# A change to a kernel

A Trainium2 kernel in Tile for eight cores. Each change is traced through the code before it is run; then its result is given, and at the end why.

## The inputs

From the reference program:

~~~python
D_MODEL = 2048
BATCH = 1
SEQ = 256
DEPTH = 1
CHUNK = 64
N_BRANCH = 4
BRANCH_WIDTH = D_MODEL // 2
POOL_WIDTH = BRANCH_WIDTH
POOL_WINDOWS = (2, 4, 8, 16)
POOL_GROUP = POOL_WIDTH // len(POOL_WINDOWS)
SSD_INNER = BRANCH_WIDTH
SSD_HEADDIM = 64
SSD_HEADS = SSD_INNER // SSD_HEADDIM
SSD_STATE = 128
SSD_GROUPS = 4
SSD_HPG = SSD_HEADS // SSD_GROUPS
SSD_CONV = 4
SSD_CONV_DIM = SSD_INNER + 2 * SSD_GROUPS * SSD_STATE
SSD_NORM_GROUPS = SSD_GROUPS
HGRN_KDIM = 128
HGRN_HEADS = BRANCH_WIDTH // HGRN_KDIM
HGRN_VDIM = BRANCH_WIDTH // HGRN_HEADS
HGRN_KEY_WIDTH = HGRN_HEADS * HGRN_KDIM
HGRN_VAL_WIDTH = HGRN_HEADS * HGRN_VDIM
MEM_TOKENS = 256
MEM_HEADS = 4
MEM_WIDTH = BRANCH_WIDTH
MEM_HEAD_DIM = MEM_WIDTH // MEM_HEADS
IN_SPLITS = (POOL_WIDTH, SSD_INNER, SSD_CONV_DIM, SSD_HEADS,
             HGRN_KEY_WIDTH, HGRN_KEY_WIDTH, HGRN_VAL_WIDTH, HGRN_VAL_WIDTH,
             MEM_WIDTH, N_BRANCH * D_MODEL)
IN_COLS = sum(IN_SPLITS)
N_EXPERTS = 64
~~~

The reference program's inputs, by name, type and shape, before any split over the cores:

~~~text
x: bfloat16 [1, 256, 2048]
mem: bfloat16 [1, 256, 2048]
w_in: bfloat16 [1, 2048, 17424]
conv_w: bfloat16 [1, 4, 2048]
conv_b: bfloat16 [1, 2048]
dt_bias: bfloat16 [1, 16]
a_log: bfloat16 [1, 16]
d_skip: bfloat16 [1, 16]
ssd_norm: bfloat16 [1, 1024]
pool_w: bfloat16 [1, 4, 256, 256]
pool_scale: bfloat16 [1, 1024]
hgrn_lb: bfloat16 [1, 1024]
hgrn_norm: bfloat16 [1, 128]
w_mem_kv: bfloat16 [1, 2048, 2048]
w_branch: bfloat16 [1, 4, 1024, 2048]
w_o: bfloat16 [1, 2048, 2048]
ln1_g: bfloat16 [1, 2048]
ln1_b: bfloat16 [1, 2048]
w_router: bfloat16 [1, 2048, 64]
router_bias: bfloat16 [1, 64]
w_exp_gate: bfloat16 [1, 64, 2048, 256]
w_exp_up: bfloat16 [1, 64, 2048, 256]
w_exp_down: bfloat16 [1, 64, 256, 2048]
w_sh_gate: bfloat16 [1, 2048, 256]
w_sh_up: bfloat16 [1, 2048, 256]
w_sh_down: bfloat16 [1, 256, 2048]
ln2_g: bfloat16 [1, 2048]
ln2_b: bfloat16 [1, 2048]
~~~

## The kernel

This version passes the check below. Parts that the changes do not touch are left out, as marked.

~~~python
import numpy as np
import concourse.bass as bass
from concourse import mybir
# ... lines 4 to 9 stand in the diff
AX = mybir.AxisListType
GROUPS = [list(range(8))]
CORES = ("core_a", "core_b", "hbm")
ALPHA = 2.0 ** 0.25
# ... lines 14 to 19 stand in the diff
        "w_branch": (None, None, None, CORES),
        "w_o": (None, CORES, None),
        "w_exp_gate": (None, CORES, None, None),
        "w_exp_up": (None, CORES, None, None),
        "w_exp_down": (None, CORES, None, None),
# ... lines 25 to 31 left out
def _consts(nc):
    c = {}
    eye = np.eye(128, dtype=np.float32)
    c["idb"] = nc.inline_tensor(_bf16(eye), name="c_idb")
    c["idh"] = nc.inline_tensor(eye.astype(np.float16), name="c_idh")
# ... lines 37 to 39 left out
    for m in LEVELS[1:]:
        same = (s // (2 * m)) == (t // (2 * m))
        masks.append(same & ((s // m) % 2 == 0) & ((t // m) % 2 == 1))
    masks.append(((s // 4) == (t // 4)) & (s <= t))
# ... lines 44 to 50 left out
    st = np.zeros((128, 2, 128), np.float32)
    st[:, 0, :] = (s < t)
    st[:, 1, :] = 1.0
    c["strict"] = nc.inline_tensor(_bf16(st), name="c_strict")
    A = np.zeros((4, 128, 2, 256), np.float32)
    for gi, w in enumerate((2, 4, 8, 16)):
# ... lines 57 to 63 left out
    io = np.broadcast_to(np.arange(CAP, dtype=np.float32)[None, :], (128, CAP)).copy()
    c["iota"] = nc.inline_tensor(io, name="c_iota")
    return c
def kernel(tc, ins, outs):
    nc = tc.nc
    C = _consts(nc)
    pid = nc.partition_id()
    V, S, G, T = nc.vector, nc.scalar, nc.gpsimd, nc.tensor
    out = outs[0][0]
    with tc.manual_schedule(engines={mybir.EngineType.PE}), tc.sbuf_pool(name="cst", bufs=1) as cp, tc.sbuf_pool(name="wts", bufs=12) as wp, \
            tc.sbuf_pool(name="act", bufs=1) as ap, \
            tc.psum_pool(name="pb", bufs=6) as pb, tc.psum_pool(name="pbig", bufs=2) as pbig:
        def bank(dt=F32, cols=512):
            return pb.tile([128, cols], dt, name="bank")
# ... lines 78 to 80 left out
        big = []
        def after(a, b, sync=True):
            tc.add_manual_dep(a.ins, b.ins.name,
                              mybir.DependencyInfo(mybir.DependencyClass.Sync if sync else mybir.DependencyClass.NoSync,
                                                   mybir.DependencyReason.DATA), reason="order")
        def bigload(out_, in_):
            ins_ = nc.sync.dma_start(out=out_, in_=in_)
            if len(big) >= INFLIGHT:
# ... lines 89 to 98 stand in the diff
        ZR = zb[:].unsqueeze(1).broadcast_to([128, 4, 128])
        def warm(n):
            jk = pbig.tile([128, 512], F32, name="py")
            for i in range(n):
                T.matmul(jk[:], zb[:], ZR, start=True, stop=True)
        idb = cp.tile([128, 128], BF, name="idb")
        nc.scalar.dma_start(out=idb[:], in_=C["idb"][:])
        x_sb = wslot()[:, 0:4096].rearrange("p (t d) -> p t d", t=2)
        xr = ins["x"][0].rearrange("(t p) d -> p t d", p=128)
        for h in range(2):
            bigload(x_sb[:, :, h * 1024:(h + 1) * 1024], xr[:, :, h * 1024:(h + 1) * 1024])
# ... lines 110 to 113 left out
        for i in range(4):
            w = wslot()
            wv = w[:].rearrange("p (k c) -> p k c", k=4)
            if i == 0:
                for hk in range(2):
                    bigload(wv[:, 2 * hk:2 * hk + 2], wir[:, 2 * hk:2 * hk + 2, bass.ds(col0, 1040)])
            else:
                bigload(wv, wir[:, i * 4:(i + 1) * 4, bass.ds(col0, 1040)])
            wA.append(wv)
        m_sb = wslot()[:, 0:4096].rearrange("p (t d) -> p t d", t=2)
        bigload(m_sb, ins["mem"][0].rearrange("(t p) d -> p t d", p=128))
        head = pid // 2
        wkr = ins["w_mem_kv"][0].rearrange("(k p) c -> p k c", p=128)
        w_k = load3(wkr[:, :, bass.ds(head * 256, 256)], 16)
        n_wv = len(big)
        w_v = load3(wkr[:, :, bass.ds(head * 256 + 1024, 256)], 16)
        w_q = load3(wir[:, :, bass.ds(head * 256 + 8208, 256)], 16)
        n_g0 = len(big)
        w_g = [load3(wir[:, :, bass.ds(pid * 256 + 9232 + n * 2048, 256)], 16) for n in range(4)]
        wr = cp.tile([128, 16, 64], BF, name="wr")
        bigload(wr[:], ins["w_router"][0].rearrange("(k p) c -> p k c", p=128))
        pws = wslot()
        pwt = pws[:, 0:2048].rearrange("p (g j c) -> p g j c", g=4, j=2)
        bigload(pwt.rearrange("p g j c -> p (g j) c"), ins["pool_w"][0].rearrange("g (j p) c -> p (g j) c", p=128))
# ... lines 138 to 144 stand in the diff
        w_b[0] = load3(wbr[:, 0:16, :], 16)
        w_o = load3(ins["w_o"][0].rearrange("(k p) c -> p k c", p=128), 2)
        def cload(name, shape, dt, src):
            t = cp.tile(shape, dt, name=name)
            G.dma_start(out=t[:], in_=src)
            return t
        prm = cp.tile([96, 128], BF, name="prm")
        V.memset(prm[:], 0.0)
        G.dma_start(out=prm[0:8, :], in_=ins["pool_scale"].rearrange("o (r p) -> (o r) p", p=128))
        G.dma_start(out=prm[8:24, :], in_=ins["ln1_g"].rearrange("o (r p) -> (o r) p", p=128))
        G.dma_start(out=prm[24:40, :], in_=ins["ln1_b"].rearrange("o (r p) -> (o r) p", p=128))
        G.dma_start(out=prm[40:56, :], in_=ins["ln2_g"].rearrange("o (r p) -> (o r) p", p=128))
        G.dma_start(out=prm[56:72, :], in_=ins["ln2_b"].rearrange("o (r p) -> (o r) p", p=128))
        G.dma_start(out=prm[72:80, :], in_=ins["ssd_norm"].rearrange("o (r p) -> (o r) p", p=128))
        cwr = ins["conv_w"][0]
        G.dma_start(out=prm[80:84, :], in_=cwr[:, bass.ds(pid * 128, 128)])
        G.dma_start(out=prm[84:88, :], in_=cwr[:, bass.ds(pid * 128 + 1024, 128)])
        G.dma_start(out=prm[88:89, :], in_=ins["conv_b"][:, bass.ds(pid * 128, 128)])
        G.dma_start(out=prm[89:90, :], in_=ins["conv_b"][:, bass.ds(pid * 128 + 1024, 128)])
        G.dma_start(out=prm[90:91, :], in_=ins["hgrn_norm"][:, :])
        idh = cload("idh", [128, 128], F16, C["idh"][:])
        f32c = cload("f32c", [128, 3, 128], F32, C["f32c"][:])
        U32, ONE32, NEG = f32c[:, 0, :], f32c[:, 1, :], f32c[:, 2, :]
        masks = cload("masks", [128, 6, 128], U8, C["masks"][:])
        strict = cload("strict", [128, 2, 128], BF, C["strict"][:])
        poolA = cload("poolA", [128, 2, 256], F16, C["poolA"][bass.ds(head, 1)].rearrange("o p t c -> p (o t) c"))
        iota = cload("iota", [128, CAP], F32, C["iota"][:])
        hp = cp.tile([128, 3, 2], BF, name="hp")
        G.dma_start(out=hp[:, 0, :], in_=ins["dt_bias"][0, bass.ds(pid * 2, 2)].partition_broadcast(128))
        G.dma_start(out=hp[:, 1, :], in_=ins["a_log"][0, bass.ds(pid * 2, 2)].partition_broadcast(128))
        dsk = cp.tile([128, 1], BF, name="dsk")
        for h in range(2):
            G.dma_start(out=dsk[h * 64:(h + 1) * 64, :],
                        in_=ins["d_skip"][0, bass.ds(pid * 2 + h, 1)].partition_broadcast(64))
        rb = cp.tile([32, 64], BF, name="rb")
        G.dma_start(out=rb[:], in_=ins["router_bias"][0, :].partition_broadcast(32))
        eps = cp.tile([128, 1], F32, name="eps")
        V.memset(eps[:], EPS)
        one = cp.tile([128, 1], F32, name="one")
        V.memset(one[:], 1.0)
        xT = ap.tile([128, 16, 256], BF, name="xT", tag="B0")
        mT = ap.tile([128, 16, 256], BF, name="mT", tag="B1")
        def sigm(dst, src):
            S.activation(dst, src, ACT.Exp, scale=-1.0)
            S.activation(dst, dst, ACT.Ln, bias=one[0:dst.shape[0], 0:1])
            S.activation(dst, dst, ACT.Exp, scale=-1.0)
        def transpose_in(src, dst, nb=4):
            for q in range(4):
                ps = bank(BF, 1024)
                pv = ps[:].rearrange("p (k t) -> p k t", k=4)
                for k in range(4):
                    for t in range(2):
                        T.transpose(pv[:, k, t * 128:(t + 1) * 128], src[:, t, (q * 4 + k) * 128:(q * 4 + k + 1) * 128], idb[:])
                if q % 2 == 0:
                    V.tensor_copy(dst[:, q * 4:q * 4 + 4, :], pv)
                else:
                    S.copy(dst[:, q * 4:q * 4 + 4, :], pv)
        accs = [bank() for _ in range(4)]
        dtpt = pbig.tile([128, 512], F32, name="py")
# ... lines 204 to 207 left out
        a_src = ap.tile([128, 8, 264], F16, name="a_src", tag="AS")
        a_rx = ap.tile([128, 8, 264], F16, name="a_rx", tag="AR")
        for i in range(4):
            if i == 3:
                prp = pbig.tile([128, 1024], BF, name="py")
                T.transpose(prp[:, 0:96], prm[:], idb[0:96, 0:96])
                par = cp.tile([128, 96], F32, name="par")
                V.tensor_copy(par[:], prp[:, 0:96])
                PSC, L1G, L1B, L2G, L2B, SSN = par[:, 0:8], par[:, 8:24], par[:, 24:40], par[:, 40:56], par[:, 56:72], par[:, 72:80]
                CWX, CWB, CBX, CBB, HGN = par[:, 80:84], par[:, 84:88], par[:, 88:89], par[:, 89:90], par[:, 90:91]
                ncb = cp.tile([128, 2], F32, name="ncb")
                V.tensor_scalar(ncb[:], par[:, 88:90], -1.0, None, ALU.mult)
                dg = ap.tile([128, 2, 4, 128], BF, name="dg", tag="h1")
                for j in (4, 5, 6, 7, 0, 1, 2, 3):
                    V.tensor_scalar(dg[:, j // 4, j % 4, :], idb[:], par[:, 80 + j:81 + j], None, ALU.mult)
            for k in range(4):
                kt = i * 4 + k
                last = kt == 15
                for ct in range(8):
                    T.matmul(accs[ct // 2][:, (ct % 2) * 256:(ct % 2) * 256 + 256], wA[i][:, k, ct * 128:(ct + 1) * 128],
                             xT[:, kt, :], start=False, stop=last, skip_group_check=True)
                for t in range(2):
                    T.matmul(dtp[:, t * 16:(t + 1) * 16], xT[:, kt, t * 128:(t + 1) * 128], wA[i][:, k, 1024:1040],
                             start=False, stop=last, skip_group_check=True)
        for b in range(4):
# ... lines 233 to 236 left out
            else:
                S.copy(o, i_)
        a_done = V.tensor_copy(a_src[:, :, 256:264].bitcast(F32).rearrange("p s (t h) -> p s t h", t=2),
                      dtp[:, 0:32].rearrange("p (t s h) -> p s t h", t=2, h=2))
        with tc.collective(replica_groups=GROUPS, shared_outs=[a_rx[:]], sems=1) as cc:
            n = cc.remote_dma_broadcast_einops(a_rx[:].bitcast(F32), a_src[:].bitcast(F32), remote_sem=cc.sems[0], rearrange="R p S f -> S p R f")
            cc.wait_inc(cc.sems[0], n, acquire=[a_rx[:]])
        after(big[n_wv], a_done)
        U_, Z_, XS_, BC_, Q_, F_, I_, GG_ = [a_rx[:, r, 0:256] for r in range(8)]
        dtr = a_rx[:, 3, 256:264].bitcast(F32).rearrange("p (t h) -> p t h", t=2)
        y03 = ap.tile([128, 2, 256], F16, name="y03")
        y12 = ap.tile([128, 2, 256], F16, name="y12")
# ... lines 249 to 255 left out
        V.tensor_copy(xh[:], xT[:, :, bass.ds((V.partition_id() % 2) * 128, 128)])
        kT = ap.tile([128, 2, 256], F16, name="kT", tag="KT")
        vm = ap.tile([128, 2, 256], F16, name="vm", tag="VM")
        qT = ap.tile([128, 2, 128], F16, name="qT", tag="qT")
        ps = bank()
# ... lines 261 to 263 left out
        S.copy(kT[:].rearrange("p c m -> p (c m)"), ps[:])
        cvb = []
        for j, src in ((1, BC_), (0, XS_)):
            ps = bank()
            for sh in range(4):
                T.matmul(ps[:, sh:256], dg[:, j, 3 - sh, :], src[:, 0:256 - sh], start=sh == 0, stop=sh == 3, skip_group_check=True)
            cvb.append(ps)
        cs = ap.tile([128, 2, 256], F32, name="cs", tag="EM")
        bch = ap.tile([128, 256], F16, name="bch", tag="bch")
        xsh = ap.tile([128, 256], F16, name="xsh")
        def conv_silu(j, dst):
# ... lines 275 to 277 left out
            return V.scalar_tensor_tensor(dst, cvb[j][:, 0:256], par[:, 89 - j:90 - j], cs[:, j, :], ALU.add, ALU.mult)
        bc_done = conv_silu(0, bch[:])
        after(big[n_g0 + 1], bc_done)
        bca = ap.tile([128, 8, 256], F16, name="bca", tag="BCA")
        with tc.collective(replica_groups=GROUPS, shared_outs=[bca[:]], sems=1) as cc:
            n = cc.remote_dma_broadcast_einops(bca[:], bch[:], remote_sem=cc.sems[0], repeat="R p f -> S p R f")
            cc.wait_inc(cc.sems[0], n, acquire=[bca[:]])
# ... lines 285 to 290 left out
        V.tensor_tensor_scan(bb[:], one[:, 0:1].broadcast_to([128, 256]), lf[:], 0.0, ALU.mult, ALU.add)
# ... lines 292 to 334 left out
        ps = bank(F16, 1024)
# ... lines 336 to 340 left out
        ps = bank()
# ... lines 342 to 345 left out
        ps = bank()
# ... lines 347 to 351 left out
        T.matmul(psc[:, 2:4], ONE32, ad[:, 0, :], start=True, stop=False)
# ... lines 353 to 360 left out
        pst = bank(F16, 1024)
        for t in range(2):
            T.transpose(pst[:, t * 128:(t + 1) * 128], xsh[:, t * 128:(t + 1) * 128], idh[:])
        pbv = psb[:].rearrange("p (h t c) -> p h t c", h=2, t=2)
        em = ap.tile([128, 2, 3, 128], F32, name="em", tag="EM")
        V.tensor_tensor(em[:, :, 0, :], pbv[:, :, 0, :], NEG.unsqueeze(1).broadcast_to([128, 2, 128]), ALU.add)
        V.tensor_tensor(em[:, :, 2, :], pbv[:, :, 1, :], NEG.unsqueeze(1).broadcast_to([128, 2, 128]), ALU.add)
# ... lines 368 to 371 left out
        xd = ap.tile([128, 2, 128], F16, name="xd")
        for t in range(2):
            for h in range(2):
                V.tensor_scalar(xd[:, t, h * 64:(h + 1) * 64], pst[:, t * 128 + h * 64:t * 128 + (h + 1) * 64],
                                dt_[:, t, h:h + 1], None, ALU.mult)
        ps = bank()
# ... lines 378 to 380 left out
        S.copy(qT[:].rearrange("p c m -> p (c m)"), ps[:, 0:256])
        qk = ap.tile([128, 6, 256], F16, name="qk", tag="QK")
        for j, m in enumerate(LEVELS):
            def hv(a, s):
                return a.rearrange("p (n s m) -> p n s m", s=2, m=m)[:, :, s, :]
            G.tensor_tensor(hv(qk[:, j, :], 1), hv(ee[:, j, :], 1), hv(qf[:], 1), ALU.mult)
# ... lines 387 to 389 left out
        att = ap.tile([128, 3, 128], F16, name="att")
        G.memset(att[:], 0.0)
        gl = ap.tile([128, 8, 256], F16, name="gl", tag="B5")
# ... lines 393 to 402 left out
        ps = bank()
        for c in range(2):
            T.matmul(ps[:, 0:256], qT[:, c, :], kT[:, c, :], start=c == 0, stop=c == 1)
        mx = ap.tile([128, 4], F32, name="mx")
        V.tensor_reduce(mx[:, 0:1], ps[:, 0:256], AX.X, ALU.max)
        V.tensor_scalar(mx[:, 1:2], mx[:, 0:1], -1.0 / 16.0, None, ALU.mult)
        pr = ap.tile([128, 256], F32, name="pr", tag="PRR")
        S.activation(pr[:], ps[:, 0:256], ACT.Exp, bias=mx[:, 1:2], scale=1.0 / 16.0, accum_out=mx[:, 2:3])
        V.reciprocal(mx[:, 3:4], mx[:, 2:3])
        prh = ap.tile([128, 256], F16, name="prh", tag="qT")
# ... lines 413 to 415 left out
        bT = ap.tile([128, 256], F16, name="bT")
        cT = ap.tile([128, 256], F16, name="cT")
        vh = V.partition_id() // 2
        V.tensor_copy(bT[:], bca[:, bass.ds(vh, 1), :].rearrange("p o f -> p (o f)"))
        V.tensor_copy(cT[:], bca[:, bass.ds(vh + 4, 1), :].rearrange("p o f -> p (o f)"))
        psg = bank()
        T.matmul(psg[:, 0:256], bT[:, 0:128], cT[:], start=True, stop=True)
        T.matmul(psg[:, 256:384], bT[:, 128:256], cT[:, 128:256], start=True, stop=True)
        mm = ap.tile([128, 2, 384], F16, name="mm", tag="PWX")
        for h in range(2):
            V.tensor_tensor(mm[:, h, :], em[:, h, :, :].rearrange("p b c -> p (b c)"), psg[:, 0:384], ALU.mult)
        def att_level(j):
# ... lines 428 to 434 left out
            V.copy_predicated(att[:, 0:3:2, :], masks[:, j - 1:j, :].broadcast_to([128, 2, 128]),
                              ph[:, 0:256].rearrange("p (t c) -> p t c", t=2))
        ps = bank(F16, 1024)
        for c in range(2):
            T.transpose(ps[:, c * 128:(c + 1) * 128], prh[:, c * 128:(c + 1) * 128], idh[:])
        pT = ap.tile([128, 2, 128], F16, name="pT")
        S.copy(pT[:].rearrange("p c m -> p (c m)"), ps[:, 0:256])
# ... lines 442 to 445 left out
        ps = bank()
        for c in range(2):
            for k in range(2):
                T.matmul(ps[:, c * 128:(c + 1) * 128], vm[:, k, c * 128:(c + 1) * 128], pT[:, k, :], start=k == 0, stop=k == 1)
        S.copy(y03[:, 1, :], ps[:, 0:256])
        ya = ap.tile([128, 8, 2, 256], F16, name="ya", tag="B2")
        yb = ap.tile([128, 8, 2, 256], F16, name="yb", tag="B3")
        def gather(dst, src):
            with tc.collective(replica_groups=GROUPS, shared_outs=[dst[:]], sems=1) as cc:
                n = cc.remote_dma_broadcast_einops(dst[:].rearrange("p r n t -> p r (n t)"), src[:].rearrange("p n t -> p (n t)"),
                                                   remote_sem=cc.sems[0], repeat="R p f -> S p R f")
                cc.wait_inc(cc.sems[0], n, acquire=[dst[:]])
# ... lines 458 to 460 left out
        for h, py in ((0, psy), (1, psy2)):
            o = py[h * 64:(h + 1) * 64, 0:256]
            T.matmul(o, xd[:, 0, h * 64:(h + 1) * 64], mm[:, h, 0:256], start=True, stop=False)
            T.matmul(o[:, 128:256], xd[:, 1, h * 64:(h + 1) * 64], mm[:, h, 256:384], start=False, stop=True)
# ... lines 465 to 469 left out
        ysd = ap.tile([128, 256], F32, name="ysd", tag="xo")
        for h, py in ((0, psy), (1, psy2)):
            r = slice(h * 64, (h + 1) * 64)
            V.scalar_tensor_tensor(ysd[r, :], xsh[r, :], dskf[r, 0:1], py[r, 0:256], ALU.mult, ALU.add)
# ... lines 474 to 479 left out
        S.activation(osq[:], po[:, 0:256], ACT.Square)
        V.tensor_tensor(y12[:, 0, :], ysd[:], zs[:], ALU.mult)
        og = ap.tile([128, 256], F32, name="og", tag="PRR")
# ... lines 483 to 486 left out
        T.matmul(pm[:, 0:256], ONE32, osq[:], start=True, stop=True)
# ... lines 488 to 491 left out
        gather(yb, y12)
        gate_mm(2, 1, gp2)
        gate_act(2, gp2)
        gp3 = bank()
# ... lines 496 to 502 stand in the diff
            V.tensor_copy(xo[:, :, j, :], xT[:, :, bass.ds(vp * 16 + j * 128, 16)])
        yp = ap.tile([128, 8, 256], F16, name="yp", tag="BCA")
        for o in range(0, 8, 2):
            ps = bank()
# ... lines 507 to 513 left out
        mgh = ap.tile([128, 2, 256], F16, name="mgh", tag="KT")
# ... lines 515 to 523 left out
        def branch(n, step):
            ps = bank()
            for d in range(2):
                for k in range(8):
                    T.matmul(ps[:, d * 256:(d + 1) * 256], w_b[n // 2][:, (n % 2) * 8 + k, d * 128:(d + 1) * 128], yk(n, k),
                             start=k == 0, stop=k == 7)
            pv = ps[:].rearrange("p (d t) -> p d t", d=2)
            if step == 0:
                V.tensor_tensor(mg[:], pv, gl[:, 2 * n:2 * n + 2, :], ALU.mult)
            else:
                tmp = ap.tile([128, 2, 256], F32, name="tmp", tag="E4")
                for d in range(2):
# ... lines 536 to 552 stand in the diff
            for r in range(2 * g, 2 * g + 4):
                if r % 4 == 3:
                    S.activation(yf[:, r, :], yb[:, r, 0, :], ACT.Copy, scale=SSN[:, r:r + 1])
# ... lines 556 to 562 stand in the diff
        def evac_part(ps, d2, engine_v, part):
            for dd in range(2):
                o = part[:, d2 // 4, :, (d2 % 4) * 2 + dd, :].rearrange("p s (j q) -> p j s q", j=2)
                i_ = ps[:, dd * 256:(dd + 1) * 256].rearrange("p (j s q) -> p j s q", j=2, s=8)
                if engine_v:
                    h = V.tensor_copy(o, i_)
                else:
                    h = S.copy(o, i_)
            return h
        for d2 in range(8):
            ps = bank()
            for dd in range(2):
                dt0 = (d2 * 2 + dd) * 128
                for k in range(2):
                    T.matmul(ps[:, dd * 256:(dd + 1) * 256], w_o[:, k, dt0:dt0 + 128], mgh[:, k, :], start=k == 0, stop=k == 1)
            wo_done = evac_part(ps, d2, d2 % 2 == 0, part)
        warm(14)
        with tc.collective(replica_groups=GROUPS, shared_outs=[prx[:]], sems=2) as cc:
            ns = [cc.remote_dma_broadcast_einops(prx[:, q], part[:, q].rearrange("p s d t -> p s (d t)"), remote_sem=cc.sems[q],
# ... lines 582 to 602 stand in the diff
            p3 = pre[:].rearrange("p (d t) -> p d t", d=16)
            mub = mu[:, 0:32].unsqueeze(1)
            rsb = mu[:, 32:64].unsqueeze(1)
            for hf in range(2):
                for eng, a, b in ((V, 0, 6), (G, 6, 8)):
                    r = slice(hf * 8 + a, hf * 8 + b)
                    sh = [128, b - a, 32]
                    pp = p3[:, r, :]
                    eng.tensor_tensor(pp, pp, mub.broadcast_to(sh), ALU.subtract)
                    eng.tensor_tensor(pp, pp, rsb.broadcast_to(sh), ALU.mult)
                    eng.tensor_tensor(pp, pp, gg[:, r].unsqueeze(2).broadcast_to(sh), ALU.mult)
# ... lines 614 to 631 stand in the diff
        hw = ap.tile([32, 2048], BF, name="hw", tag="HW")
        ww = ap.tile([32, 64], F32, name="ww")
        rps = bank()
        warm(8)
        hw_done = []
        def ln1_half(q):
            r = slice(q * 8, q * 8 + 8)
            S.copy(hh[:, r, :], h1[:, r, :])
            ps = bank(BF, 1024)
            for k in range(8):
                T.transpose(ps[0:32, k * 128:(k + 1) * 128], hh[:, q * 8 + k, :], idb[:])
            for k in range(8):
                T.matmul(rps[0:32, 0:64], hh[:, q * 8 + k, :], wr[:, q * 8 + k, :], start=(q == 0 and k == 0), stop=False)
            S.copy(hw[:, q * 1024:q * 1024 + 512], ps[0:32, 0:512])
            hw_done.append(V.tensor_copy(hw[:, q * 1024 + 512:q * 1024 + 1024], ps[0:32, 512:1024]))
# ... lines 647 to 653 stand in the diff
                                               sizes={"j": 2})
            cc.wait_inc(cc.sems[0], n, acquire=[H[:]])
        sc = ap.tile([32, 64], F32, name="sc")
        sigm(sc[:], rps[0:32, 0:64])
        ch = ap.tile([32, 64], F32, name="ch")
        V.tensor_tensor(ch[:], sc[:], rb[:], ALU.add)
# ... lines 660 to 663 left out
        V.tensor_tensor(gsc[:], g8[:, :, 0], g8[:, :, 1], ALU.add)
# ... lines 665 to 670 left out
        V.copy_predicated(cm[:], gm[:].unsqueeze(2).broadcast_to([32, 8, 8]), ch[:].rearrange("p (g e) -> p g e", g=8))
        etop = ap.tile([32, 8], F32, name="etop")
        V.max(etop[:], cm[:].rearrange("p g e -> p (g e)"))
        wt = ap.tile([32, 64], F32, name="wt")
        wsum = ap.tile([32, 2], F32, name="wsum")
        V.scalar_tensor_tensor(wt[:], cm[:].rearrange("p g e -> p (g e)"), etop[:, 7:8], sc[:], ALU.is_ge, ALU.mult)
# ... lines 677 to 683 stand in the diff
            cc.wait_inc(cc.sems[0], n, acquire=[W[:]])
        def glu(ps, nw, dst):
            sgt = ap.tile([128, 2 * nw], F32, name="glus%d" % nw, tag="E4")
            sigm(sgt[:], ps[:, 0:2 * nw])
            V.tensor_tensor(sgt[:], sgt[:], ps[:, 0:2 * nw], ALU.mult)
            V.tensor_tensor(dst, sgt[:], ps[:, 2 * nw:4 * nw], ALU.mult)
        hT = ap.tile([128, 16, 256], BF, name="hT", tag="B2")
        for q in range(4):
            ps = bank(BF, 1024)
            pv = ps[:].rearrange("p (k t) -> p k t", k=4)
            for k in range(4):
                for j in range(2):
                    T.transpose(pv[:, k, j * 128:(j + 1) * 128], H[:, j, q * 4 + k:2048:16], idb[:])
            if q % 2 == 0:
                S.copy(hT[:, q * 4:q * 4 + 4, :], pv)
            else:
                V.tensor_copy(hT[:, q * 4:q * 4 + 4, :], pv)
        warm(6)
        wm = ap.tile([128, 2, 8], F32, name="wm")
        V.tensor_copy(wm[:], W[:, :, bass.ds(vp * 8, 8)])
        sel = ap.tile([128, 2, 8], BF, name="sel")
        V.tensor_scalar(sel[:], wm[:], 0.0, None, ALU.is_gt)
        ps = bank()
        T.matmul(ps[:, 0:8], strict[:, 0, :], sel[:, 0, :], start=True, stop=True)
        T.matmul(ps[:, 8:16], strict[:, 1, :], sel[:, 0, :], start=True, stop=False)
        T.matmul(ps[:, 8:16], strict[:, 0, :], sel[:, 1, :], start=False, stop=True)
        pos = ap.tile([128, 16], F32, name="pos")
        V.tensor_scalar(pos[:], sel[:].rearrange("p j e -> p (j e)"), 1.0, -1e4, ALU.subtract, ALU.mult)
        V.tensor_tensor(pos[:], pos[:], ps[:, 0:16], ALU.add)
        Gt = ap.tile([128, 2, 8, CAP], BF, name="Gt", tag="EM")
        Gw = ap.tile([128, 2, 8, CAP], BF, name="Gw", tag="QK")
        posv = pos[:].rearrange("p (j e) -> p j e", j=2)
        for q in range(4):
# ... lines 717 to 722 stand in the diff
        n_e = len(big)
        for q in range(4):
            for i in range(2):
                e = 2 * q + i
                wes[e] = (load3(weg[e].rearrange("(k p) c -> p k c", p=128), 16, "B1" if e == 4 else None),
# ... lines 728 to 734 stand in the diff
            for half in range(4):
                ps = bank()
                for k in range(4):
                    kt = half * 4 + k
                    for j in range(2):
                        T.matmul(ps[:, k * 128:(k + 1) * 128], H[:, j, kt * 128:(kt + 1) * 128],
# ... lines 741 to 744 left out
                else:
                    S.copy(o, ps[:])
            xgs[q] = xg
        def gate_up(e):
            ps = bank()
            for wi in range(2):
                for f in range(2):
                    o = ps[:, (wi * 2 + f) * CAP:(wi * 2 + f + 1) * CAP]
                    for k in range(16):
                        T.matmul(o, wes[e][wi][:, k, f * 128:(f + 1) * 128], xgs[e // 2][:, k, (e % 2) * CAP:(e % 2 + 1) * CAP],
                                 start=k == 0, stop=k == 15)
            a = ap.tile([128, 2, CAP], BF, name="aex%d" % (e % 3))
            glu(ps, CAP, a[:].rearrange("p f t -> p (f t)"))
            acts[e] = a
        def down(q):
            for c in range(4):
                py = pbig.tile([128, 512], F32, name="py")
                for f in range(2):
                    for i in range(2):
                        T.matmul(py[i * CAP:(i + 1) * CAP, :], acts[2 * q + i][:, f, :],
                                 wes[2 * q + i][2][:, f, c * 512:(c + 1) * 512], start=f == 0, stop=f == 1)
                o = ysb2[q // 2][:, q % 2, c * 512:(c + 1) * 512]
                if c % 2 == 0:
                    V.tensor_copy(o, py[:])
                else:
                    S.copy(o, py[:])
# ... lines 771 to 774 left out
        gate_up(2)
        down(0)
        gather_tok(2)
        gate_up(3)
# ... lines 779 to 796 stand in the diff
        gate_up(5)
        down(2)
        GwT = ap.tile([128, 4, 256], BF, name="GwT", tag="PWX")
        ps = bank(BF, 1024)
        for q in range(4):
            for j in range(2):
                T.transpose(ps[:, q * 256 + j * 128:q * 256 + (j + 1) * 128],
                            Gw[:, j, 2 * q:2 * q + 2, :].rearrange("p e c -> p (e c)"), idb[:])
        S.copy(GwT[:].rearrange("p q t -> p (q t)"), ps[:])
        def combine(qs, dst, with_shared):
            for d2 in range(8):
                ps = bank()
                for dd in range(2):
                    dt0 = (d2 * 2 + dd) * 128
                    o = ps[:, dd * 256:(dd + 1) * 256]
                    for n_, q in enumerate(qs):
                        T.matmul(o, ysb2[q // 2][:, q % 2, dt0:dt0 + 128], GwT[:, q, :], start=n_ == 0,
                                 stop=n_ == len(qs) - 1 and not with_shared)
# ... lines 815 to 822 stand in the diff
            ns = [cc.remote_dma_broadcast_einops(prxe[:, q], early[:, q].rearrange("p s d t -> p s (d t)"), remote_sem=cc.sems[q],
                                                 rearrange="R p S f -> S p R f") for q in range(2)]
            for q in range(2):
                cc.wait_inc(cc.sems[q], ns[q], acquire=[prxe[:, q]])
# ... lines 827 to 846 stand in the diff
            ps = bank(BF, 1024)
            for k in range(8):
# ... lines 849 to 855 stand in the diff
            for q in range(2):
                cc.wait_inc(cc.sems[q], ns[q], acquire=[fin[:, q]])
        for q in range(2):
            nc.sync.dma_start(out=ov[:, q], in_=fin[:, q])
~~~

## The check

Each version is built for the chip and then run in the instruction-level simulator with its race detector on. The run must end, and the outputs must be finite and agree with the reference within bounds. A version can fail by a data race, a semaphore race, a deadlock, NaN or inf, wrong values, a read of memory that it has not written, or a refusal by the build. The simulator fills memory that was never written with NaN and refuses most reads of bytes that still belong to an earlier tile. Tile gives a tile its slot at its first write; tiles of one tag take their slots in the order in which the code first writes them, while other ready work may be reordered; a deadlock over slots is found when the kernel is built.

## Change 1, to the kernel above

~~~diff
--- before.py
+++ after.py
@@ -4,6 +4,7 @@
 F32 = mybir.dt.float32
 F16 = mybir.dt.float16
 BF = mybir.dt.bfloat16
+I32 = mybir.dt.int32
 U8 = mybir.dt.uint8
 ACT = mybir.ActivationFunctionType
 ALU = mybir.AluOpType
@@ -14,6 +15,7 @@
 EPS = 1e-5
 LEVELS = (128, 64, 32, 16, 8, 4)
 CAP = 64
+BASE = 64
 INFLIGHT = 2
 def input_shard_spec():
     return {
@@ -89,10 +91,13 @@
                 after(ins_, big[-INFLIGHT])
             big.append(ins_)
             return ins_
-        def load3(src, a, tag=None):
+        def load3(src, a, tag=None, chain=True):
             w = wslot() if tag is None else ap.tile([128, 4096], BF, name="wx", tag=tag)
             v = w[:, 0:4096].rearrange("p (a c) -> p a c", a=a)
-            bigload(v, src)
+            if chain:
+                bigload(v, src)
+            else:
+                nc.sync.dma_start(out=v, in_=src)
             return v
         zb = cp.tile([128, 128], BF, name="zb")
         V.memset(zb[:], 0.0)
@@ -138,7 +143,7 @@
         wshg = pws[:, 2048:3072].rearrange("p (w k c) -> p w k c", w=2, k=16)
         bigload(wshg[:, 0], ins["w_sh_gate"][0].rearrange("(p k) c -> p k c", p=128))
         bigload(wshg[:, 1], ins["w_sh_up"][0].rearrange("(p k) c -> p k c", p=128))
-        wsh = cp.tile([128, 2, 16, 32], BF, name="wsh")
+        wsh = cp.tile([128, 16, 2, 32], BF, name="wsh")
         wbr = ins["w_branch"][0].rearrange("n (k p) c -> p (n k) c", p=128)
         n_wb = len(big)
         w_b = [None, load3(wbr[:, 16:32, :], 16)]
@@ -496,7 +501,7 @@
         for d in range(2):
             gate_mm(3, d, gp3)
         gate_act(3, gp3)
-        G.tensor_copy(wsh[:], wshg)
+        G.tensor_copy(wsh[:].rearrange("p k w c -> p w k c"), wshg)
         xo = ap.tile([128, 16, 2, 16], BF, name="xo", tag="xo")
         vp = V.partition_id()
         for j in range(2):
@@ -536,17 +541,22 @@
                     V.tensor_tensor(tmp[:, d], pv[:, d], gl[:, 2 * n + d, :], ALU.mult)
                     V.tensor_tensor((mgh if step == 3 else mg)[:, d], mg[:, d], tmp[:, d], ALU.add)
         branch(3, 0)
+        branch(0, 1)
         yf = ap.tile([128, 8, 256], F16, name="yf", tag="SG")
         fac = ap.tile([128, 4, 256], F32, name="fac", tag="AS")
         sq32 = ap.tile([128, 8, 256], BF, name="sq32", tag="AR")
         S.activation(sq32[:, 0:4], yb[:, 0:4, 0, :], ACT.Square)
         V.tensor_tensor(sq32[:, 4:8], yb[:, 4:8, 0, :], yb[:, 4:8, 0, :], ALU.mult)
-        branch(2, 1)
+        nps = []
         for g in range(0, 4, 2):
             ps = bank()
             for gg in range(2):
                 for j in range(2):
                     T.matmul(ps[:, gg * 256:(gg + 1) * 256], strict[:, 1, :], sq32[:, 2 * (g + gg) + j, :], start=j == 0, stop=j == 1)
+            nps.append(ps)
+        branch(2, 2)
+        for g in (0, 2):
+            ps = nps[g // 2]
             fv = fac[:, g:g + 2, :].rearrange("p g t -> p (g t)")
             S.activation(fv, ps[:], ACT.Ln, scale=1.0 / 256.0, bias=eps[:, 0:1])
             S.activation(fv, fv, ACT.Exp, scale=-0.5)
@@ -556,7 +566,6 @@
                     G.tensor_tensor(yf[:, r, :], yf[:, r, :], fac[:, r // 2, :], ALU.mult)
                 else:
                     V.scalar_tensor_tensor(yf[:, r, :], yb[:, r, 0, :], SSN[:, r:r + 1], fac[:, r // 2, :], ALU.mult, ALU.mult)
-        branch(0, 2)
         branch(1, 3)
         part = ap.tile([128, 2, 8, 8, 32], F16, name="part", tag="B1")
         prx = ap.tile([128, 2, 8, 256], F16, name="prx", tag="B2")
@@ -582,21 +591,24 @@
                                                  rearrange="R p S f -> S p R f") for q in range(2)]
             for q in range(2):
                 cc.wait_inc(cc.sems[q], ns[q], acquire=[prx[:, q]])
-        def layer_norm(pre, dst, gg, bb_, half_done=None):
-            pvt = pre[:].rearrange("p (d t) -> p t d", d=16)
-            sq = ap.tile([128, 512], F32, name="lnsq", tag="E4")
-            st = ap.tile([128, 64], F32, name="lnst")
-            S.activation(sq[:], pre[:], ACT.Square)
-            V.tensor_reduce(st[:, 0:32], pvt, AX.X, ALU.add)
-            V.tensor_reduce(st[:, 32:64], sq[:].rearrange("p (d t) -> p t d", d=16), AX.X, ALU.add)
-            warm(5)
+        def layer_norm(sums, resid, pre, dst, gg, bb_, half_done=None):
+            sq = ap.tile([128, 2, 256], F32, name="lnsq", tag="E4")
+            st = ap.tile([128, 2, 64], F32, name="lnst")
+            for q in range(2):
+                pq = pre[:, q * 256:(q + 1) * 256]
+                V.scalar_tensor_tensor(pq, resid[:, q * 256:(q + 1) * 256], ALPHA, sums[q][:, 0:256], ALU.mult, ALU.add)
+                S.activation(sq[:, q], pq, ACT.Square)
+                V.tensor_reduce(st[:, q, 0:32], pq.rearrange("p (d t) -> p t d", d=8), AX.X, ALU.add)
+                V.tensor_reduce(st[:, q, 32:64], sq[:, q].rearrange("p (d t) -> p t d", d=8), AX.X, ALU.add)
+            warm(4)
             pl = bank()
-            T.matmul(pl[:, 0:64], ONE32, st[:], start=True, stop=True)
+            for q in range(2):
+                T.matmul(pl[:, 0:64], ONE32, st[:, q, :], start=q == 0, stop=q == 1)
             mu = ap.tile([128, 64], F32, name="lnmu")
-            V.tensor_scalar(mu[:], pl[:, 0:64], 1.0 / 2048.0, None, ALU.mult)
+            V.tensor_scalar(mu[:, 0:32], pl[:, 0:32], 1.0 / 2048.0, None, ALU.mult)
             m2 = ap.tile([128, 32], F32, name="lnm2")
-            V.tensor_tensor(m2[:], mu[:, 0:32], mu[:, 0:32], ALU.mult)
-            V.tensor_tensor(mu[:, 32:64], mu[:, 32:64], m2[:], ALU.subtract)
+            V.scalar_tensor_tensor(m2[:], mu[:, 0:32], -1.0, mu[:, 0:32], ALU.mult, ALU.mult)
+            V.scalar_tensor_tensor(mu[:, 32:64], pl[:, 32:64], 1.0 / 2048.0, m2[:], ALU.mult, ALU.add)
             V.tensor_scalar(mu[:, 32:64], mu[:, 32:64], 0.0, None, ALU.max)
             S.activation(mu[:, 32:64], mu[:, 32:64], ACT.Ln, bias=eps[:, 0:1])
             S.activation(mu[:, 32:64], mu[:, 32:64], ACT.Exp, scale=-0.5)
@@ -614,18 +626,13 @@
                     eng.tensor_tensor(dst[:, r, :], pp, bb_[:, r].unsqueeze(2).broadcast_to(sh), ALU.add)
                 if half_done is not None:
                     half_done(hf)
-        def sum_parts(rxs):
-            ps = bank()
+        def sum_parts(rx, ps, first, last):
             for q in range(2):
-                n = 0
-                for rx in rxs:
-                    for r in range(8):
-                        T.matmul(ps[:, q * 256:(q + 1) * 256], idh[:], rx[:, q, r, :], start=n == 0, stop=n == 8 * len(rxs) - 1)
-                        n += 1
-            return ps
-        ps = sum_parts([prx])
+                for r in range(8):
+                    T.matmul(ps[q][:, 0:256], idh[:], rx[:, q, r, :], start=first and r == 0, stop=last and r == 7)
+        ps1 = [bank(), bank()]
+        sum_parts(prx, ps1, True, True)
         pre = ap.tile([128, 512], F32, name="pre", tag="ADB")
-        V.scalar_tensor_tensor(pre[:], xo[:].rearrange("p d j q -> p (d j q)"), ALPHA, ps[:], ALU.mult, ALU.add)
         h1 = ap.tile([128, 16, 32], F32, name="h1", tag="h1")
         hh = ap.tile([128, 16, 32], BF, name="hh", tag="kf")
         hl = ap.tile([128, 16, 32], BF, name="hl", tag="qf")
@@ -647,7 +654,7 @@
             V.tensor_tensor(hl[:, r, :], h1[:, r, :], hh[:, r, :], ALU.subtract)
             for k in range(8):
                 T.matmul(rps[0:32, 0:64], hl[:, q * 8 + k, :], wr[:, q * 8 + k, :], start=False, stop=(q == 1 and k == 7))
-        layer_norm(pre, h1[:], L1G, L1B, ln1_half)
+        layer_norm(ps1, xo[:].rearrange("p d j q -> p (d j q)"), pre, h1[:], L1G, L1B, ln1_half)
         H = ap.tile([128, 2, 2048], BF, name="H", tag="B0")
         with tc.collective(replica_groups=GROUPS, shared_outs=[H[:]], sems=1) as cc:
             n = cc.remote_dma_broadcast_einops(H[:], hw[:], remote_sem=cc.sems[0], repeat="R (j p) c -> S (R p) j c",
@@ -677,7 +684,7 @@
         V.tensor_reduce(wsum[:, 0:1], wt[:], AX.X, ALU.add)
         V.reciprocal(wsum[:, 1:2], wsum[:, 0:1])
         ww_done = V.tensor_scalar(ww[:], wt[:], wsum[:, 1:2], 2.5, ALU.mult, ALU.mult)
-        W = ap.tile([128, 2, 64], F32, name="W")
+        W = ap.tile([128, 2, 64], F32, name="W", tag="bch")
         with tc.collective(replica_groups=GROUPS, shared_outs=[W[:]], sems=1) as cc:
             n = cc.remote_dma_broadcast_einops(W[:], ww[:], remote_sem=cc.sems[0], repeat="R (j p) c -> S (R p) j c",
                                                sizes={"j": 2})
@@ -717,6 +724,18 @@
             V.tensor_tensor(Gt[:, :, 2 * q:2 * q + 2, :], iota[:].unsqueeze(1).unsqueeze(1).broadcast_to([128, 2, 2, CAP]),
                             posv[:, :, 2 * q:2 * q + 2].unsqueeze(3).broadcast_to([128, 2, 2, CAP]), ALU.is_equal)
         G.tensor_tensor(Gw[:], Gt[:], wm[:].unsqueeze(3).broadcast_to([128, 2, 8, CAP]), ALU.mult)
+        s64 = ap.tile([128, 2, 64], BF, name="s64", tag="qT")
+        G.tensor_scalar(s64[:], W[:], 0.0, None, ALU.is_gt)
+        pcn = bank()
+        for j in range(2):
+            T.matmul(pcn[:, 0:64], strict[:, 1, :], s64[:, j, :], start=j == 0, stop=j == 1)
+        for j in range(2):
+            T.matmul(pcn[:, 64:72], strict[:, 1, :], sel[:, j, :], start=j == 0, stop=j == 1)
+        cnt = ap.tile([128, 1], F32, name="cnt")
+        cnti = ap.tile([128, 9], I32, name="cnti")
+        V.tensor_reduce(cnt[:], pcn[:, 0:64], AX.X, ALU.max)
+        V.tensor_copy(cnti[:, 8:9], cnt[:])
+        V.tensor_copy(cnti[:, 0:8], pcn[:, 64:72])
         ysb2 = [ap.tile([128, 2, 2048], BF, name="ysb%d" % i, tag="B%d" % (3 + i)) for i in range(2)]
         weg, weu, wed = ins["w_exp_gate"][0], ins["w_exp_up"][0], ins["w_exp_down"][0]
         xgs, wes, acts = {}, {}, {}
@@ -728,7 +747,7 @@
                           load3(weu[e].rearrange("(k p) c -> p k c", p=128), 16, "B4" if e == 4 else None),
                           load3(wed[e].rearrange("(k p) c -> p k c", p=128), 2))
         after(big[n_wb + 1], y12_done)
-        after(big[n_e + 6], wo_done)
+        after(big[n_e + 5], wo_done)
         after(big[n_e + 9], ww_done)
         def gather_tok(q):
             xg = ap.tile([128, 16, 128], BF, name="xg%d" % (q % 2), tag=("AS", "AR")[q % 2])
@@ -779,18 +798,19 @@
         wsd = ap.tile([128, 512], BF, name="wsd", tag="gs")
         for j in range(4):
             G.dma_start(out=wsd[32 * j:32 * j + 32, :], in_=ins["w_sh_down"][0][:, j * 512:(j + 1) * 512])
-        psh, psu = bank(), bank()
-        for w, ps in enumerate((psh, psu)):
-            for k in range(16):
-                T.matmul(ps[0:32, 0:256], wsh[:, w, k, :], hT[:, k, :], start=k == 0, stop=k == 15)
+        psh = bank()
+        for k in range(16):
+            T.matmul(psh[0:64, 0:256], wsh[:, k], hT[:, k, :], start=k == 0, stop=k == 15)
         sgs = ap.tile([32, 256], F32, name="sgs", tag="zs")
+        sup = ap.tile([32, 256], F32, name="sup", tag="PRR")
         sigm(sgs[:], psh[0:32, 0:256])
         V.tensor_tensor(sgs[:], sgs[:], psh[0:32, 0:256], ALU.mult)
+        V.tensor_copy(sup[:], psh[32:64, 0:256])
         ash = ap.tile([128, 4, 256], BF, name="ash", tag="ADB")
         G.memset(ash[:], 0.0)
         for j in range(4):
             r = slice(32 * j, 32 * j + 32)
-            V.tensor_tensor(ash[r, j, :], sgs[:], psu[0:32, 0:256], ALU.mult)
+            V.tensor_tensor(ash[r, j, :], sgs[:], sup[:], ALU.mult)
         gate_up(4)
         down(1)
         gather_tok(3)
@@ -815,8 +835,8 @@
                     if with_shared:
                         T.matmul(o, wsd[:, dt0 % 512:dt0 % 512 + 128], ash[:, dt0 // 512, :], start=False, stop=True)
                 evac_part(ps, d2, d2 % 2 == 0, dst)
-        early = ap.tile([128, 2, 8, 8, 32], F16, name="early", tag="B0")
-        prxe = ap.tile([128, 2, 8, 256], F16, name="prxe", tag="B1")
+        early = ap.tile([128, 2, 8, 8, 32], F16, name="early", tag="B1")
+        prxe = ap.tile([128, 2, 8, 256], F16, name="prxe", tag="B3")
         prx2 = ap.tile([128, 2, 8, 256], F16, name="prx2", tag="B2")
         combine((0, 1, 2), early, True)
         with tc.collective(replica_groups=GROUPS, shared_outs=[prxe[:]], sems=2) as cc:
@@ -827,20 +847,87 @@
         gate_up(6)
         gate_up(7)
         down(3)
-        part2 = ap.tile([128, 2, 8, 8, 32], F16, name="part2", tag="B0")
+        part2 = ap.tile([128, 2, 8, 8, 32], F16, name="part2", tag="B1")
         combine((3,), part2, False)
-        warm(14)
+        ps2 = [bank(), bank()]
+        sum_parts(prxe, ps2, True, False)
+        warm(4)
         with tc.collective(replica_groups=GROUPS, shared_outs=[prx2[:]], sems=2) as cc:
             ns = [cc.remote_dma_broadcast_einops(prx2[:, q], part2[:, q].rearrange("p s d t -> p s (d t)"), remote_sem=cc.sems[q],
                                                  rearrange="R p S f -> S p R f") for q in range(2)]
             for q in range(2):
                 cc.wait_inc(cc.sems[q], ns[q], acquire=[prx2[:, q]])
-        ps = sum_parts([prxe, prx2])
+        rv = nc.values_load(cnti[0:1, 8:9], min_val=0, max_val=256,
+                            skip_runtime_bounds_check_because="a count of at most 256 tokens")
+        with tc.If(rv > BASE):
+            ovf = ap.tile([128, 2, 8, 8, 32], F16, name="ovf", tag="B1")
+            V.memset(ovf[:], 0.0)
+            with tc.For_i(0, 8, 1) as e:
+                ne = nc.values_load(cnti[0:1, bass.ds(e, 1)], min_val=0, max_val=256,
+                                    skip_runtime_bounds_check_because="a count of at most 256 tokens")
+                with tc.If(ne > BASE):
+                    wgo = load3(weg[bass.ds(e, 1)].rearrange("o (k p) c -> p (o k) c", p=128), 16, chain=False)
+                    wuo = load3(weu[bass.ds(e, 1)].rearrange("o (k p) c -> p (o k) c", p=128), 16, chain=False)
+                    wdo = load3(wed[bass.ds(e, 1)].rearrange("o (k p) c -> p (o k) c", p=128), 2, chain=False)
+                    for c in range((256 - BASE + CAP - 1) // CAP):
+                        with tc.If(ne > BASE + c * CAP):
+                            po_ = ap.tile([128, 2, 2], F32, name="po_")
+                            V.tensor_scalar(po_[:, :, 0:1], posv[:, :, bass.ds(e, 1)], float(BASE + c * CAP), None, ALU.subtract)
+                            V.tensor_copy(po_[:, :, 1:2], wm[:, :, bass.ds(e, 1)])
+                            gto = ap.tile([128, 2, CAP], BF, name="gto", tag="bT")
+                            gwo = ap.tile([128, 2, CAP], BF, name="gwo", tag="cT")
+                            V.tensor_tensor(gto[:], iota[:].unsqueeze(1).broadcast_to([128, 2, CAP]),
+                                            po_[:, :, 0:1].broadcast_to([128, 2, CAP]), ALU.is_equal)
+                            V.tensor_tensor(gwo[:], gto[:], po_[:, :, 1:2].broadcast_to([128, 2, CAP]), ALU.mult)
+                            xgo = ap.tile([128, 16, CAP], BF, name="xgo", tag="AS")
+                            for h in range(2):
+                                ps = bank()
+                                for k in range(8):
+                                    for j in range(2):
+                                        T.matmul(ps[:, k * CAP:(k + 1) * CAP], H[:, j, (h * 8 + k) * 128:(h * 8 + k + 1) * 128], gto[:, j, :],
+                                                 start=j == 0, stop=j == 1)
+                                V.tensor_copy(xgo[:, h * 8:h * 8 + 8, :].rearrange("p k c -> p (k c)"), ps[:])
+                            ps = bank()
+                            for wi, w in enumerate((wgo, wuo)):
+                                for f in range(2):
+                                    for k in range(16):
+                                        T.matmul(ps[:, (wi * 2 + f) * CAP:(wi * 2 + f + 1) * CAP], w[:, k, f * 128:(f + 1) * 128], xgo[:, k, :],
+                                                 start=k == 0, stop=k == 15)
+                            aco = ap.tile([128, 2, CAP], BF, name="aco", tag="pT")
+                            glu(ps, CAP, aco[:].rearrange("p f t -> p (f t)"))
+                            yo = ap.tile([CAP, 2048], BF, name="yo", tag="SG")
+                            for q in range(4):
+                                ps = bank()
+                                for f in range(2):
+                                    T.matmul(ps[0:CAP, :], aco[:, f, :], wdo[:, f, q * 512:(q + 1) * 512], start=f == 0, stop=f == 1)
+                                S.copy(yo[:, q * 512:(q + 1) * 512], ps[0:CAP, :])
+                            ps = bank(BF, 1024)
+                            for j in range(2):
+                                T.transpose(ps[0:CAP, j * 128:(j + 1) * 128], gwo[:, j, :], idb[:])
+                            gwt = ap.tile([CAP, 256], BF, name="gwt", tag="xd")
+                            V.tensor_copy(gwt[:], ps[0:CAP, 0:256])
+                            for dt0 in range(16):
+                                ps = bank()
+                                T.matmul(ps[:, 0:256], yo[:, dt0 * 128:(dt0 + 1) * 128], gwt[:], start=True, stop=True)
+                                o = ovf[:, dt0 // 8, :, dt0 % 8, :].rearrange("p s (j q) -> p j s q", j=2)
+                                V.tensor_tensor(o, o, ps[:, 0:256].rearrange("p (j s q) -> p j s q", j=2, s=8), ALU.add)
+            prxo = ap.tile([128, 2, 8, 256], F16, name="prxo", tag="B4")
+            with tc.collective(replica_groups=GROUPS, shared_outs=[prxo[:]], sems=2) as cc:
+                ns = [cc.remote_dma_broadcast_einops(prxo[:, q], ovf[:, q].rearrange("p s d t -> p s (d t)"), remote_sem=cc.sems[q],
+                                                     rearrange="R p S f -> S p R f") for q in range(2)]
+                for q in range(2):
+                    cc.wait_inc(cc.sems[q], ns[q], acquire=[prxo[:, q]])
+            for q in range(2):
+                ps = bank()
+                for r in range(8):
+                    T.matmul(ps[:, 0:256], idh[:], prxo[:, q, r, :], start=r == 0, stop=r == 7)
+                hq = h1[:, q * 8:q * 8 + 8, :].rearrange("p d t -> p (d t)")
+                V.scalar_tensor_tensor(hq, ps[:, 0:256], 1.0 / ALPHA, hq, ALU.mult, ALU.add)
+        sum_parts(prx2, ps2, False, True)
         pre2 = ap.tile([128, 512], F32, name="pre2", tag="EM")
-        V.scalar_tensor_tensor(pre2[:], h1[:].rearrange("p d t -> p (d t)"), ALPHA, ps[:], ALU.mult, ALU.add)
         ob = ap.tile([128, 16, 32], BF, name="ob", tag="VM")
         fo = ap.tile([32, 2, 1024], BF, name="fo", tag="HW")
-        fin = ap.tile([128, 2, 2, 1024], BF, name="fin", tag="B3")
+        fin = ap.tile([128, 2, 2, 1024], BF, name="fin", tag="B0")
         ov = out.rearrange("(j q) (h c) -> q h j c", j=2, h=2)
         warm(8)
         def ln2_half(q):
@@ -849,7 +936,7 @@
                 T.transpose(ps[0:32, k * 128:(k + 1) * 128], ob[:, q * 8 + k, :], idb[:])
             S.copy(fo[:, q, 0:512], ps[0:32, 0:512])
             V.tensor_copy(fo[:, q, 512:1024], ps[0:32, 512:1024])
-        layer_norm(pre2, ob[:], L2G, L2B, ln2_half)
+        layer_norm(ps2, h1[:].rearrange("p d t -> p (d t)"), pre2, ob[:], L2G, L2B, ln2_half)
         with tc.collective(replica_groups=GROUPS, shared_outs=[fin[:]], sems=2) as cc:
             ns = [cc.remote_dma_broadcast_einops(fin[:, q], fo[:, q], remote_sem=cc.sems[q], repeat="R (j p) c -> S (R p) j c",
                                                  sizes={"j": 2}) for q in range(2)]
~~~

### Trace

1. The hunks in order.
 - `I32` and `BASE = 64` are new constants.
 - `load3` gains `chain`.
 - `wsh` becomes [128,16,2,32], filled through a rearranged view.
 - Branch order becomes 3,0,2,1; two banks are kept in `nps`.
 - `layer_norm` works per half; `st` is [128,2,64]; `pl` accumulates twice.
 - `sum_parts` writes two banks, `ps1` or `ps2`.
 - `W` moves to tag `bch`.
 - `s64` (tag `qT`), `pcn`, `cnt` and `cnti` are new.
 - A manual dependency moves from `n_e + 6` to `n_e + 5`.
 - The shared gate and up use one bank `psh`, with `sup` on tag `PRR`.
 - `early` and `part2` go to B1, `prxe` to B3, `fin` to B0.
 - A runtime `If` with `For_i`, inner `If`s and a collective is added.

2. Shared expert. `wsh[:, k]` is [128,2,32], contiguous, 64 columns, so `psh[0:64, 0:256]` takes 64 partitions: rows 0-31 gate, 32-63 up. The copy into `wsh[...].rearrange("p k w c -> p w k c")` matches `wshg` in (p w k c). `sup` is copied from `psh[32:64]`, a quadrant start, to partitions 0-31. The product has `sgs` and `sup` both starting at partition 0, so the Trainium skill's quadrant warning for two SBUF inputs does not apply. `PRR` holds `pr`, `og`, then `sup`; 1024 B per partition each. Closed.

3. Branches. Step 0 is `branch(3, 0)`, which sets `mg`; steps 1 and 2 add n=0 and n=2; step 3 is n=1 and writes `mgh`. `w_b[n // 2]` is read as 1,0,1,0, both loaded earlier. n=1 needs `yf` (the normalised SSD rows), written in the `for g in (0, 2)` loop before `branch(1, 3)`. Are two held banks plus the branch bank too many? Three of six, and the Ln that frees each `nps` bank waits on no later PE work. The definition of `yk` is left out; the pool result `yp` is written before the branches.

4. Layer norm, q=0: `pq` is columns 0:256, that is d 0..7 by t 32, and `prx[:, 0, r, :]` has (d t) = 8*32. q=1 gives d 8..15. One PSUM input per instruction (`sums[q]`). `pl` gets `start` at q=0 and `stop` at q=1, giving sums over 16 d and 128 partitions, 2048 values. `m2` = -mean², then `mu[:,32:64]` = pl/2048 + m2 is the variance. Same value as before.

5. Open accumulation in `ps2`. `sum_parts(prxe, ps2, True, False)` starts two groups; `sum_parts(prx2, ps2, False, True)` ends them. Could another start clear the written bits between? Per the Trainium skill's PSUM page, `first_mm` clears the whole 2 KiB bank. Each q has its own bank, and later tiles take other slots while `ps2` lives. Each q bank gets one start, at r=0. In the overflow code one bank at a time joins these two. Closed by `ps2 = [bank(), bank()]`.

6. Counts. `s64` is 1 where W > 0; the all-ones `strict[:, 1, :]` sums over partitions and j. The second group `pcn[:, 64:72]` starts after the first is complete; its start clears bits only, not data. Values ≤256 in fp32 convert to I32 exactly. `cnti[:, 8:9]` and `cnti[:, 0:8]` are both written by V long before `values_load`. W is gathered to all cores, so `rv` is equal on all eight and the collective inside the `If` is entered by all or by none.

7. Tags.
 - `bch`: [128,256] F16 = 512 B and W = 2*64*4 = 512 B; `bch` is last read by its own send, long before.
 - B1: `part`, the e=4 gate weights, `early`, `part2`, `ovf`. `early` follows `gate_up(4)` in PE order, which reads those weights, so no cycle.
 - B3: `ysb0`, then `prxe`. `combine((0, 1, 2))` reads `ysb0`; `combine((3,))` reads only `ysb2[1]`. The receive of `prxe` can start once the first combine is done, and that combine does not wait for it.
 - B4: e=4 up weights, `ysb1`, `prxo`; `prxo` follows `combine((3,))`.
 - B0: `xT`, `H`, `fin`. H must live for the overflow reads, and `early` has left that tag. `fin` is first written after the `If`.
 All of these on B0, B1, B3 and B4 are 8192 B tiles.

8. Space. `W` gives up 512 B. `lnst` grows by 256 B; `cnt`, `cnti`, `po_` need 4, 36 and 16 B before padding. The sum does not grow at 32 B padding (256+32+64+32 = 384).

9. Dependency `after(big[n_e + 5], wo_done)`. n_e+5 is expert 1's down load. `wo_done` needs `w_o` and `mgh`, loaded or made from earlier entries; nothing before `wo_done` reads an expert weight. No cycle.

10. Overflow body. c runs 0,1,2 with offsets 64, 128, 192, covering positions to 255; slots below 64 are in the normal path, so no token is counted twice. e=0, 4, 7 index `posv`, `wm`, `weg` with eight experts each. `gto` [128,2,64] BF 256 B fits `bT`'s 512; `xgo` 2048 B fits `AS`; `yo` 4096 B equals `yf`; `gwt` 512 B equals `xd`; `aco` fits `pT`. `ps` of eight 64-column groups is 512 columns, one bank. For dt0=15, `ovf[:, 1, :, 7, :]` agrees with `evac_part` at d2=7, dd=1. `chain=False` keeps these loads out of `big`, so no manual edge crosses the block boundary.

11. Adding it back. `hq` becomes h1 + sum/ALPHA, and `layer_norm` multiplies by ALPHA, so the overflow enters once. The write of `h1` precedes the read as `resid` through the same tile. Is the body entered at all? 256 tokens by 8 choices over 64 experts is 32 on average; the earlier version kept only 64 slots per expert and passed, which suggests, but does not prove, that `rv > BASE` is false. If it is true, step 10 still gives right values.

12. Control flow against the PE's manual order. Issue stays in code order; Tile treats an `If` as one unit. `ps2`, `h1`, `H` and `cnti` are written before it. Whether a collective or a nested loop is accepted inside an `If` under a manual schedule is not settled by the printed lines, nor is a three-dimensional stationary operand `wsh[:, k]`; its columns are contiguous, however.

13. Weighing. No value error, slot cycle or unordered access was found. The riskiest new access is the second accumulation into `ps2` across the conditional block; the one-bank-per-half allocation closes it. The tag move of `prxe` onto B3 is closed by `combine((3,))` reading only B4. What remains is a refusal by the build over the collective inside the conditional. The forecast is a pass.

Verdict before the run: it passes the check (chance of passing: 70 in 100).

### Result

The version deadlocked.

~~~text
concourse.bass_interp.DeadlockException: Deadlock detected!
Tile bank_2599 (needed by I-2561, BassTileConditionalBlock from kernel.py::862) is waiting for a slot of tag 'bank' (without tag= or offset=, a tile's tag is its name) of pool 'pb' (bufs=6); only 2 of that tag's slots are held (by bank_2525, bank_2526), but this control-flow block can't start until as many are free as its body uses.
If the tiles on a line above must be live at the same time, raise bufs= for their tag or give some of them another tag.
Core 0, ins I-3178, InstMatmult from kernel.py::632 deadlocked waiting for instruction I-2561, BassTileConditionalBlock from kernel.py::862 to start in instruction I-3178
Core 0, ins I-3179, InstMatmult from kernel.py::632 deadlocked waiting for instruction I-3178, InstMatmult from kernel.py::632 to start in instruction I-3179
Core 0, ins I-3180, InstMatmult from kernel.py::632 deadlocked waiting for instruction I-3179, InstMatmult from kernel.py::632 to start in instruction I-3180
Core 0, ins I-3187, InstMatmult from kernel.py::632 deadlocked waiting for instruction I-3186, InstMatmult from /op
~~~

## Trying a fix

The message says that the conditional block at line 862, `with tc.If(rv > BASE):`, wants slots of tag 'bank' (`bufs=6`), and that it starts only when as many are free as its body uses. `bank_2525` and `bank_2526` hold two. These are the two tiles of `ps2 = [bank(), bank()]`, first written by `sum_parts(prxe, ps2, True, False)` before the block. Their release needs `layer_norm(ps2, ...)`, which follows `sum_parts(prx2, ps2, False, True)`, line 632, I-3178, itself waiting for I-2561, the block. So four slots stay free, and the body, whose every `ps` is a `bank()`, asks for more. Holding `ps2` open across the block set this off. The message is cut at its end. A repair must keep the body off that tag; `pbig` has two banks, and no `py` tile lives across the block, so the early sum can stay.

~~~diff
--- before.py
+++ after.py
@@ -78,4 +78,6 @@
         def bank(dt=F32, cols=512):
             return pb.tile([128, cols], dt, name="bank")
+        def obank(dt=F32, cols=512):
+            return pbig.tile([128, cols], dt, name="py")
         def wslot():
             return wp.tile([128, 4160], BF, name="w")
@@ -882,5 +884,5 @@
                             xgo = ap.tile([128, 16, CAP], BF, name="xgo", tag="AS")
                             for h in range(2):
-                                ps = bank()
+                                ps = obank()
                                 for k in range(8):
                                     for j in range(2):
@@ -888,5 +890,5 @@
                                                  start=j == 0, stop=j == 1)
                                 V.tensor_copy(xgo[:, h * 8:h * 8 + 8, :].rearrange("p k c -> p (k c)"), ps[:])
-                            ps = bank()
+                            ps = obank()
                             for wi, w in enumerate((wgo, wuo)):
                                 for f in range(2):
@@ -898,9 +900,9 @@
                             yo = ap.tile([CAP, 2048], BF, name="yo", tag="SG")
                             for q in range(4):
-                                ps = bank()
+                                ps = obank()
                                 for f in range(2):
                                     T.matmul(ps[0:CAP, :], aco[:, f, :], wdo[:, f, q * 512:(q + 1) * 512], start=f == 0, stop=f == 1)
                                 S.copy(yo[:, q * 512:(q + 1) * 512], ps[0:CAP, :])
-                            ps = bank(BF, 1024)
+                            ps = obank(BF, 1024)
                             for j in range(2):
                                 T.transpose(ps[0:CAP, j * 128:(j + 1) * 128], gwo[:, j, :], idb[:])
@@ -908,5 +910,5 @@
                             V.tensor_copy(gwt[:], ps[0:CAP, 0:256])
                             for dt0 in range(16):
-                                ps = bank()
+                                ps = obank()
                                 T.matmul(ps[:, 0:256], yo[:, dt0 * 128:(dt0 + 1) * 128], gwt[:], start=True, stop=True)
                                 o = ovf[:, dt0 // 8, :, dt0 % 8, :].rearrange("p s (j q) -> p j s q", j=2)
@@ -919,5 +921,5 @@
                     cc.wait_inc(cc.sems[q], ns[q], acquire=[prxo[:, q]])
             for q in range(2):
-                ps = bank()
+                ps = obank()
                 for r in range(8):
                     T.matmul(ps[:, 0:256], idh[:], prxo[:, q, r, :], start=r == 0, stop=r == 7)
~~~

The body then asks for no 'bank' slot, and at most the two `py` slots, which `down(3)` and `warm(4)` give back before it. Each body tile is read out before its successor but one is needed, so two slots suffice, also for the nested blocks. PSUM stays at eight banks of 2 KiB. The remaining risk is a fault that this deadlock hid: another tag held across the block, or the collective inside it. That leaves a pass more likely than not. Chance of passing: 66 in 100.

The patched version passed the check.

The pass confirms that the body builds on the two `py` slots with `ps2` held open across it; it does not show that `rv > BASE` was ever true, and the patched version was not run on a chip. The patch cures the fault. The early sum of `prxe` stays, and the body now rotates over two slots. "A repair must keep the body off that tag" was too strong: starting both sums after the block would also leave no 'bank' slot held across it, but would give up the early sum. That was not tried. The six changed calls were tested together, none alone.

## Why change 1 failed

The rule comes from the message: Tile starts a control-flow block only when as many slots of a tag are free as its body uses for tiles not written before it. The demand is not printed. The body makes 2+1+4+1+16 = 24 bank calls in each of three `c` chunks and two after the loop, 74 in all, and a refusal with two of six held means more than four. Before the change there was no such block, and one bank took both sums, after both receives.

On a chip. The build stops while the instructions are being ordered, so no program exists and nothing reaches a chip.

The trace in hindsight. Step 5 went wrong. It said "later tiles take other slots while `ps2` lives" and "In the overflow code one bank at a time joins these two", as if free slots were taken one tile at a time, as in straight-line code. The second sentence is false, because the block needs its banks free together before it starts. Step 3 did count banks, "Three of six", but only for the branches; the same count was never made for the conditional.

Step 12 noted that Tile treats an `If` as one unit and that `ps2` is written before it, but asked only about data order and what the build accepts. The printed code had what called for the count: `bufs=6`, two banks opened before the block and closed after it, 74 `bank()` calls inside, and PE in manual order.

Step 13 then named the accumulation across the block as the riskiest access and closed it with "one-bank-per-half allocation", the very lines that hold the two slots. The suspected refusals of the collective inside the `If` and of the `wsh[:, k]` operand did not arise: the patched version keeps both.

To carry over. When a tile is written before a Tile control-flow block, not used in it and last used after it, as an accumulation held open across the block is, add the slots so held to those the block's body uses for the same tag and compare with `bufs`. The number of calls in the body can be larger than the number of slots it uses, which is at most `bufs`. If the held tile or the body moves to another pool, repeat the count for every user of that pool that is live together with it; the 74 calls here built on two `py` slots because no other `py` tile lives across the block.
